# A change to a kernel

A Trainium2 kernel in raw Bass. Each change is traced through the code before it is run; then its result is given, and at the end why.

## The inputs

From the reference program:

~~~python
D_MODEL = 2048
BATCH = 1
SEQ = 256
DEPTH = 1
N_META = 16
CHUNK = 128
Q_BLOCK = 128
RET_HEADS = 8
RET_QK_DIM = 128
RET_V_DIM = 128
MLA_HEADS = 8
MLA_NOPE = 128
MLA_ROPE = 64
MLA_V = 128
MLA_Q_RANK = 512
MLA_KV_RANK = 256
D_MIX = RET_HEADS * RET_V_DIM + MLA_HEADS * MLA_V
IN_SIZES = (RET_HEADS * RET_QK_DIM, RET_HEADS * RET_QK_DIM, RET_HEADS * RET_V_DIM,
            RET_HEADS * RET_V_DIM, MLA_Q_RANK, MLA_KV_RANK, MLA_ROPE)
D_IN = sum(IN_SIZES)
D_FF = 5632
ROPE_THETA = 10000.0
EPS = 1e-6
kernel_name = "hymba_retnet_mla_macaron_sandwich"
_drawn_inputs = setup_inputs
def setup_inputs(seed: int = 0) -> dict:
    key = jax.random.key(seed)
    ks = jax.random.split(key, 24)
    L = DEPTH
    return {
        "x": jax.random.normal(ks[0], (BATCH, SEQ, D_MODEL), jnp.float32),
        "meta_tokens": jax.random.normal(ks[1], (N_META, D_MODEL), jnp.float32),
        "ffn1_pre_norm": _gain(ks[2], (L, D_MODEL)),
        "ffn1_w_gate": _normal(ks[3], (L, D_MODEL, D_FF), D_MODEL),
        "ffn1_w_up": _normal(ks[4], (L, D_MODEL, D_FF), D_MODEL),
        "ffn1_w_down": _normal(ks[5], (L, D_FF, D_MODEL), D_FF),
        "ffn1_post_norm": _gain(ks[6], (L, D_MODEL)),
        "mix_pre_norm": _gain(ks[7], (L, D_MODEL)),
        "w_in": _normal(ks[8], (L, D_MODEL, D_IN), D_MODEL),
        "ret_group_norm": _gain(ks[9], (L, RET_HEADS * RET_V_DIM)),
        "mla_q_norm": _gain(ks[10], (L, MLA_Q_RANK)),
        "mla_w_uq": _normal(ks[11], (L, MLA_Q_RANK, MLA_HEADS * (MLA_NOPE + MLA_ROPE)), MLA_Q_RANK),
        "mla_kv_norm": _gain(ks[12], (L, MLA_KV_RANK)),
        "mla_w_uk": _normal(ks[13], (L, MLA_KV_RANK, MLA_HEADS * MLA_NOPE), MLA_KV_RANK),
        "mla_w_uv": _normal(ks[14], (L, MLA_KV_RANK, MLA_HEADS * MLA_V), MLA_KV_RANK),
        "w_out": _normal(ks[15], (L, D_MIX, D_MODEL), D_MIX),
        "mix_post_norm": _gain(ks[16], (L, D_MODEL)),
        "ffn2_pre_norm": _gain(ks[17], (L, D_MODEL)),
        "ffn2_w_gate": _normal(ks[18], (L, D_MODEL, D_FF), D_MODEL),
        "ffn2_w_up": _normal(ks[19], (L, D_MODEL, D_FF), D_MODEL),
        "ffn2_w_down": _normal(ks[20], (L, D_FF, D_MODEL), D_FF),
        "ffn2_post_norm": _gain(ks[21], (L, D_MODEL)),
    }
def setup_inputs(seed=0):
    import zlib
    import numpy as np
    out = dict(_drawn_inputs(seed))
    spreads = {}
    factors = {'ffn1_pre_norm': 2.695,
     'ffn1_post_norm': 3.858,
     'ret_group_norm': 33.688,
     'mla_q_norm': 8.0,
     'mla_kv_norm': 8.0,
     'mix_post_norm': 11.242,
     'ffn2_pre_norm': 18.984,
     'ffn2_post_norm': 33.92}
    for name, (base, spread) in spreads.items():
        noise = np.random.default_rng([zlib.crc32(name.encode()), seed]).standard_normal(out[name].shape)
        drawn = base * np.exp(spread * noise) if base else spread * noise
        out[name] = __import__('jax').numpy.asarray(drawn.astype(out[name].dtype))
    for name, factor in factors.items():
        out[name] = (out[name] * factor).astype(out[name].dtype)
    return out
~~~

## The kernel

This version passes the check below. Parts that the changes do not touch are left out, as marked.

~~~python
from contextlib import ExitStack
import numpy as np
import concourse.bass as bass
from concourse import mybir
ACT = mybir.ActivationFunctionType
ALU = mybir.AluOpType
AX = mybir.AxisListType
F32 = mybir.dt.float32
F32R = mybir.dt.float32r
P = 128
DM, FF = 2048, 5632
REAL, META = 256, 16
TOK = REAL + META
KC = DM // P
HEADS, DH, ROPE = 8, 128, 64
Q_RANK, KV_RANK = 512, 256
QC, CC = Q_RANK // P, KV_RANK // P
EPS = 1e-6
MLA_SCALE = float(DH + ROPE) ** -0.5
PAIRS = HEADS // 2
UNIT = 2048
SLOTS = 3
SEG = 512
SEGS = FF // SEG
FFN_UNITS = 12 * SEGS
PRE_UNITS = 7
PAIR_UNITS = 11
# ... lines 28 to 33 stand in the diff
C_CQ, C_CKV, C_KR = 4096, 4608, 4864
A_FFN = (0, 4 + 4 * SEGS + 4 + 4 * PAIRS)
A_MIX = 4 + 4 * SEGS
# ... lines 37 to 44 stand in the diff
GAINS = G_KV + CC
def pair_unit(p, j):
    if isinstance(p, int):
        return U_MIX + (j if p == 0 else PAIR_UNITS + 15 * (p - 1) + j)
    raise TypeError("give loops their own base")
def constants():
    pos = np.concatenate([META + np.arange(REAL), np.arange(META)]).astype(np.float32)
    def rope(dim):
        inv = np.float32(10000.0) ** (-np.arange(0, dim, 2, dtype=np.float32) / np.float32(dim))
        ang = (pos[:, None] * inv[None, :]).astype(np.float32)
        c, s = np.cos(ang).T, np.sin(ang).T
        reps = P // dim
        return np.stack([np.concatenate([c, c] * reps), np.concatenate([-s, s] * reps)])
    tri = np.where(np.arange(P)[None, :] <= np.arange(P)[:, None], 0.0, -1e30)
# ... lines 59 to 74 left out
def build(nc, a, out):
    ctx = ExitStack()
    with ctx:
# ... lines 78 to 102 left out
        ckv_hi = sb("ckv_hi", [P, CC, 3 * P], F32R)
        ckv_lo = sb("ckv_lo", [P, CC, 3 * P], F32R)
        cq_hi = sb("cq_hi", [P, QC, REAL], F32R)
        cq_lo = sb("cq_lo", [P, QC, REAL], F32R)
# ... lines 107 to 124 left out
        MIX = TOK + 3 * REAL + 2 * 640 + 2 * 3 * P + 2 * REAL + 2 * TOK + QC * REAL
# ... lines 126 to 132 left out
        keep = carve(mix, 2 * TOK + QC * REAL, 2 * TOK + QC * REAL)[:, 0, :]
        lat_sq = mix[:, TOK + 3 * REAL:TOK + 3 * REAL + 4 * TOK].rearrange("p (a n) -> p a n", n=TOK)
        ckv_f = keep[:, 0:2 * TOK].rearrange("p (a n) -> p a n", n=TOK)
        cq_f = keep[:, 2 * TOK:].rearrange("p (a n) -> p a n", n=REAL)
# ... lines 137 to 142 left out
        bank = [ctx.enter_context(nc.psum_tensor(f"bank{i}", [P, 512], F32)) for i in range(8)]
# ... lines 144 to 150 left out
        lo_ready = sem("lo_ready")
# ... lines 152 to 156 left out
        h_ready = sem("h_ready")
        h_last = sem("h_last")
        post_scaled = sem("post_scaled")
# ... lines 160 to 205 left out
        lat_read = sem("lat_read")
# ... lines 207 to 227 left out
        def split_parts(u0, kind):
            if kind == "kr":
# ... lines 230 to 232 left out
            if kind == "uq":
                src = slot(raw, u0, k=QC, n=QC * 384).rearrange("p k (h n) -> p k h n", h=2)
                hi, lo = (slot(r, u0, k=QC, n=QC * 384) for r in (w_hi, w_lo))
# ... lines 236 to 238 left out
            n = CC * 256 if kind == "ukv" else UNIT
            return [tuple(x[:, u0 % SLOTS, 0:n] for x in (raw, w_hi, w_lo))]
        def pair_kind(j):
            return {8: "uq", 9: "ukv", 10: "ukv"}.get(j, "full")
        kt = {name: a[name].rearrange("(k p) n -> p k n", p=P) for name in
              ("ffn1_w_gate", "ffn1_w_up", "ffn1_w_down", "ffn2_w_gate", "ffn2_w_up",
               "ffn2_w_down", "w_in", "mla_w_uq", "mla_w_uk", "mla_w_uv", "w_out")}
# ... lines 246 to 254 left out
        def _(sp):
            def load(u, u0, halves):
                if not (isinstance(u, int) and u < SLOTS):
                    sp.wait_ge(lo_ready, u - SLOTS + 1)
                for d, s in halves:
                    sp.dma_start(d, s).then_inc(raw_full[u0 % SLOTS], 16)
            def gate_up(u, u0, w, col, kh):
                v = slot(raw, u0, k=8)
                load(u, u0, [(v[:, 4 * i:4 * i + 4, :],
                              kt[w][:, 8 * kh + 4 * i:8 * kh + 4 * i + 4, bass.ds(col, 256)])
                             for i in range(2)])
            def down(u, u0, w, k0, k1, q):
                v = slot(raw, u0, k=4)
                load(u, u0, [(v[:, 2 * i:2 * i + 2, :], kt[w][:, bass.ds(k, 2), q * 512:q * 512 + 512])
                             for i, k in enumerate((k0, k1))])
            def ffn_loads(f, between=None):
# ... lines 271 to 277 stand in the diff
                half(U, U, 0, between)
                half(U + 4, U + 4, 256)
                with sp.Fori(0, SEGS - 1) as i:
                    u0 = U + 8
                    u = sp.snap(i * 12 + u0)
                    col0 = sp.snap(i * SEG + SEG)
                    col1 = sp.snap(i * SEG + SEG + 256)
                    k0 = sp.snap(i * 4)
                    k1 = sp.snap(i * 4 + 2)
                    half(u, u0, col0)
                    for q in range(4):
                        down(u + 4 + q, u0 + 4 + q, dn, k0, k1, q)
                    half(u + 8, u0 + 8, col1)
                for q in range(4):
                    u = U + FFN_UNITS - 4 + q
                    down(u, u, dn, 4 * SEGS - 4, 4 * SEGS - 2, q)
            def pair_loads(u, u0, c256, c384, p2):
                for b, c in enumerate((C_RK, C_RQ, C_RV, C_RG)):
                    for kh in range(2):
                        gate_up(u + 2 * b + kh, u0 + 2 * b + kh, "w_in", c256[c], kh)
                v = slot(raw, u0 + 8, k=QC, n=QC * 384)
# ... lines 299 to 301 left out
                for j, w in enumerate(("mla_w_uk", "mla_w_uv")):
                    v = slot(raw, u0 + 9 + j, k=CC, n=CC * 256)
# ... lines 304 to 312 left out
                    sp.dma_start(x_sb[:, :, cs], a["x"].rearrange("(t p) d -> p t d", p=P)[:, :, cs]).then_inc(x_in[i], 16)
            def beside_first_units(j):
                if j < 2:
                    x_loads(((1, 2), (3,))[j])
                    return
                for name, at0, rows in (("ffn1_post_norm", G_POST[0], KC), ("mix_pre_norm", G_PRE[1], KC),
                                        ("mix_post_norm", G_POST[1], KC), ("ffn2_pre_norm", G_PRE[2], KC),
                                        ("ffn2_post_norm", G_POST[2], KC), ("ret_group_norm", G_RET, HEADS),
                                        ("mla_q_norm", G_Q, QC), ("mla_kv_norm", G_KV, CC)):
                    sp.dma_start(gain_rows[at0:at0 + rows, :],
                                 a[name].rearrange("o (c p) -> (o c) p", p=P)).then_inc(gains_in, 16)
                for t, name in ((rope_ret, "rope_ret"), (rope_mla, "rope_mla"), (mask, "mask")):
                    sp.dma_start(t[:, :, :], a[name].rearrange("t p n -> p t n")).then_inc(tables_in, 16)
# ... lines 326 to 340 stand in the diff
                sp.dma_start(decay, a["decay"][src_p]).then_inc(decay_in, 16)
                sp.dma_start(decay_meta[0:META], a["decay_meta"][src_p]).then_inc(decay_in, 16)
            cols = {c: c for c in (0, C_RK, C_RV, C_RG)}
            pair_loads(U_MIX, U_MIX, cols, 0, 0)
            sp.wait_ge(lat_normed, 2)
            decay_load(0)
            with sp.Fori(0, PAIRS - 1) as i:
                u0 = U_MIX + PAIR_UNITS
                u = sp.snap(i * 15 + u0)
                cols = {c: sp.snap(i * 256 + (256 + c)) for c in (0, C_RK, C_RV, C_RG)}
                c384 = sp.snap(i * 384 + 384)
                p2 = sp.snap(i * 2 + 2)
                k0 = sp.snap(i * 2)
# ... lines 354 to 371 left out
            ffn_loads(1, between=reload)
# ... lines 373 to 379 left out
        def _(pool):
# ... lines 381 to 409 left out
            def add_to_residual(stage, n):
                for c in range(KC):
# ... lines 412 to 414 left out
                    nc.gpsimd.tensor_tensor(h[:, c, 0:n], h[:, c, 0:n], acc_t[:, c, 0:n], ALU.add).then_inc(h_ready, 1)
# ... lines 416 to 426 left out
        def _(act_e):
            def copy(o, i):
                return nc.scalar.activation(o, i, ACT.Copy)
            def split(u, u0, kind="full", filled=0):
                act_e.wait_ge(raw_full[u0 % SLOTS], filled + FILL * (u0 // SLOTS + 1))
                if not (isinstance(u, int) and u < SLOTS):
                    act_e.wait_ge(unit_used, u - SLOTS + 1)
                for src, hi, _ in split_parts(u0, kind):
                    last = copy(hi, src)
                last.then_inc(hi_ready, 1)
# ... lines 437 to 442 left out
            def operand_hi(stage, c, n):
                act_e.wait_ge(h_ready, stage * KC + c + 1)
# ... lines 445 to 464 left out
            def ffn(f, n, tail):
                U = U_FFN[f]
                def silu(ch):
                    for c in range(2):
                        act_e.wait_ge(gate_scaled, ch + c + 1)
                        nc.scalar.activation(sil[:, c, 0:n], sil[:, c, 0:n], ACT.Silu).then_inc(silu_done, 1)
                def act_hi(ch, half):
                    for c in range(2):
                        act_e.wait_ge(act_done, ch + c + 1)
                        copy(dn_hi[:, 2 * half + c, 0:n], act[:, c, 0:n]).then_inc(act_hi_done, 1)
                ch = 44 * f
                for j in range(2 - f, 8):
                    if j == 5:
                        std(4 * f, n)
                    split(U + j + 2, U + j + 2)
                    if j == 5:
                        silu(ch)
                    if j == 6:
                        act_hi(ch, 0)
                        silu(ch + 2)
                    if j == 7:
                        act_hi(ch + 2, 1)
                with act_e.Fori(0, SEGS - 1) as i:
                    u0 = U + 8
                    u = act_e.snap(i * 12 + u0)
                    c0 = act_e.snap(i * 4 + (ch + 4))
                    filled = act_e.snap(i * (12 // SLOTS * FILL))
                    for j in range(12):
                        split(u + (j + 2), u0 + j + 2, filled=filled)
# ... lines 494 to 502 left out
                last_units(2 * f, U + FFN_UNITS - 4, tail)
            def last_units(stage, u, tail, after_first=None):
                n = (TOK, REAL, REAL)[stage]
                nc.scalar.activation(small[:, 15:16], eps, ACT.Sqrt)
                for q in range(4):
                    tail(u + q)
                    if q == 0 and after_first is not None:
# ... lines 510 to 516 left out
            def swap_halves(index, src, n, width):
# ... lines 518 to 520 left out
                for b in range(P // width):
                    o = b ^ 1
                    last = copy(swap[b * width:(b + 1) * width, 0:n], src[o * width:(o + 1) * width, 0:n])
                last.then_inc(swapped, 1)
            def pair_projections(j, u, r0, h0, first):
# ... lines 526 to 539 left out
                if j == 9:
                    for c in range(2):
                        copy(mla_k[:, c, :], bank[(3, 0)[c]][:, 0:TOK]).then_inc(mk_ready, 1)
                    for c in range(2):
                        act_e.wait_ge(v_tr, h0 + c + 1)
                        b = bank[(5, 7)[c]]
                        copy(ret_v[:, c, 0:REAL], b[:, 0:REAL])
                        copy(ret_v[0:META, c, REAL:], b[0:META, REAL:3 * P]).then_inc(v_ready, 1)
            def attention(j, h0, m0):
                if j == 1:
                    for c in range(2):
                        act_e.wait_ge(ret_out, h0 + c + 1)
                        copy(ret_o[:, c, :], bank[4 + 2 * c][:, 0:REAL])
# ... lines 553 to 572 left out
                for t in range(2):
                    act_e.wait_ge(neg_max, hd * 2 + (t + 1))
                    nc.scalar.activation(probs[:, t, :], probs[:, t, :], ACT.Exp, bias=small[:, 4 + t:5 + t],
                                         accum_out=small[:, 6 + t:7 + t]).then_inc(exp_done, 1)
            def probs_copy(hd):
                act_e.wait_ge(probs_tr, hd + 1)
                copy(sc[:, 0, 0:3 * P], bank[5][:, 0:3 * P])
                copy(sc[0:META, 0, 3 * P:640], bank[7][0:META, 0:REAL]).then_inc(probsT_ready, 1)
            def mix_hi_ret(h0, m0, c, dst=dn_hi):
                act_e.wait_ge(ret_f, h0 + c + 1)
                copy(dst[:, c, 0:REAL], ret_o[:, c, :]).then_inc(mix_hi_done, 1)
            def mix_hi_mla(hd, c, dst=dn_hi):
                act_e.wait_ge(mla_out, hd + 1)
                copy(dst[:, 2 + c, 0:REAL], bank[4 + 2 * c][:, 0:REAL]).then_inc(mix_hi_done, 1)
# ... lines 587 to 593 stand in the diff
                    split(UNIT_AT_CHUNK.index(c), UNIT_AT_CHUNK.index(c))
                if c == 0:
                    act_e.wait_ge(gains_ready, 1)
                    residual_in(0)
                if c + 1 < KC:
                    residual_in(c + 1)
                operand_hi(0, c, TOK)
            split(3, 3)
            act_e.wait_ge(x_tr, KC)
            act_e.wait_ge(ones_set, 2)
# ... lines 604 to 610 stand in the diff
                for c in range(tiles):
                    act_e.wait_ge(lat_read, before + c + 1)
                    nc.scalar.activation(lat_sq[:, c, 0:n], f[:, c, 0:n], ACT.Square).then_inc(lat_sqd, 1)
            def latent_std(index, rank, n):
                act_e.wait_ge(lat_ms, index + 1)
                nc.scalar.activation(rstd[:, 0:n], bank[7][:, 0:n], ACT.Sqrt, bias=eps, scale=1.0 / rank).then_inc(lat_std, 1)
            def latent_hi(before, tiles, n, f, dst):
                for c in range(tiles):
                    act_e.wait_ge(lat_normed, before + c + 1)
                    copy(dst[:, c, 0:n], f[:, c, 0:n]).then_inc(lat_hi_done, 1)
            for j in range(1, PRE_UNITS):
# ... lines 622 to 629 stand in the diff
                    latent_square(0, CC, TOK, ckv_f)
            act_e.wait_ge(spilled, 16)
            for j in range(PAIR_UNITS):
                u = U_MIX + j
                split(u + 2, u + 2, kind=pair_kind(j + 2))
                if j == 1:
                    latent_std(0, KV_RANK, TOK)
                    latent_square(CC, QC, REAL, cq_f)
                    latent_hi(0, CC, TOK, ckv_f, ckv_hi)
                if j == 3:
                    latent_std(1, Q_RANK, REAL)
                    latent_hi(CC, QC, REAL, cq_f, cq_hi)
                pair_projections(j, U_MIX, 1, 0, True)
            def pair_projection_units(u, u0, h0, h1, r0, filled):
                for j in range(PAIR_UNITS):
# ... lines 645 to 648 left out
                    split(u + (j + 2), u0 + j + 2, kind=pair_kind(j + 2), filled=filled)
# ... lines 650 to 652 left out
            with act_e.Fori(0, PAIRS - 2) as i:
# ... lines 654 to 660 left out
                for j in range(PAIR_UNITS, 15):
                    split(u + (j + 2), u0 + j + 2, kind=pair_kind(j + 2), filled=filled)
# ... lines 663 to 665 left out
            split(v + 2, v + 2)
            attention(1, h0, 0)
            split(v + 3, v + 3)
            exps(h0)
            split(v + 4, v + 4)
# ... lines 671 to 674 left out
            split(v + 5, v + 5)
# ... lines 676 to 678 left out
            last_units(1, v + 4, lambda u: split(u + 2, u + 2), lambda: mix_hi_mla(h0 + 1, 1, hn_hi))
            residual_operand(2, REAL)
            last = U_ALL - 1
            def tail2(u):
                if u + 2 <= last:
                    split(u + 2, u + 2)
            ffn(1, REAL, tail2)
            for b in range(4):
                for t in range(2):
                    act_e.wait_ge(out_tr, 2 * b + t + 1)
                    copy(raw[:, t, b * 512:(b + 1) * 512], bank[4 * t + b][:, :]).then_inc(out_ready, 1)
        @block.tensor
        def _(pe):
            mm = nc.tensor.matmul
            def keep_warm(b, count):
                for _ in range(count):
                    mm(b[:, 0:P], ones[:, :], ones[:, :], start=True, stop=True)
# ... lines 696 to 699 left out
            def first_unit(u, u0, kh, banks, n, fine, after=None):
                pe.wait_ge(lo_ready, u + 1)
                wh, wl = slot(w_hi, u0, k=8), slot(w_lo, u0, k=8)
                last = None
                for k in range(8):
                    kk = 8 * kh + k
                    pe.wait_ge(hn_ready, fine + kk + 1)
                    for c in range(2):
                        cs = slice(c * P, (c + 1) * P)
                        last = mm3(bank[banks[c]][:, 0:n], wh[:, k, cs], wl[:, k, cs],
                                   hn_hi[:, kk, 0:n], hn_lo[:, kk, 0:n], kk == 0, kk == KC - 1)
                    if k == 7:
                        last.then_inc(unit_used, 1)
                    if after is not None:
                        after(kk)
            def proj_unit(u, u0, kh, banks, n, between=None):
                pe.wait_ge(lo_ready, u + 1)
                wh, wl = slot(w_hi, u0, k=8), slot(w_lo, u0, k=8)
                last = None
                for c in range(2):
                    if c == 1 and between is not None:
                        between()
                    for k in range(8):
                        kk = 8 * kh + k
                        cs = slice(c * P, (c + 1) * P)
                        last = mm3(bank[banks[c]][:, 0:n], wh[:, k, cs], wl[:, k, cs],
                                   hn_hi[:, kk, 0:n], hn_lo[:, kk, 0:n], kk == 0, kk == KC - 1)
                last.then_inc(unit_used, 1)
            def down_unit(u, u0, first_bank, n, dn=(dn_hi, dn_lo), phases=(((0, 1, 2, 3), None),), tiles=False,
# ... lines 729 to 732 left out
                for ks, before in phases:
                    for i in order:
                        if before is not None:
# ... lines 736 to 754 left out
            def feature_sum(norm, n):
                if norm % 2 == 0:
                    pe.wait_ge(ssq_ready, norm + 1)
                    sum_term(norm, n, ssq, True, True).then_inc(ms_done, 1)
                    return
                for k in (1, 2):
                    pe.wait_ge(squared, KC * norm + 12 + k + 1)
                    sum_term(norm, n, tmp[:, k, :], False, False)
                pe.wait_ge(ssq_ready, norm + 1)
                sum_term(norm, n, ssq, False, False)
                pe.wait_ge(squared, KC * norm + KC)
                sum_term(norm, n, tmp[:, 3, :], False, True).then_inc(ms_done, 1)
            def sum_term(norm, n, src, start, stop):
                for t, (t0, t1) in enumerate(token_tiles(n)):
# ... lines 769 to 772 left out
                def before(i):
                    if i == 3:
                        pe.wait_ge(squared, KC * norm + 13)
                        sum_term(norm, n, tmp[:, 0, :], True, False)
                return before
            def spread_factor(norm, n):
                pe.wait_ge(diag_done, norm + 1)
                for t0, t1 in token_tiles(n):
                    last = mm(sum_bank(norm)[:, t0:t1], ones[0:t1 - t0, :], rstd[0:t1 - t0, t0:t1], start=t0 == 0,
                              stop=True, skip_group_check=True)
                last.then_inc(spread, 1)
            def ffn(f, n, after=None):
                U = U_FFN[f]
# ... lines 786 to 796 stand in the diff
                    if j == 5:
                        if f == 0:
                            pe.wait_ge(gains_ready, 2)
# ... lines 800 to 806 stand in the diff
                    u = pe.snap(i * 12 + u0)
                    c0 = pe.snap(i * 4 + (ch + 4))
                    a0 = pe.snap(i * 4 + A)
                    for j in range(4):
                        if j == 0:
                            pe.wait_ge(gate_scaled, c0 - 2)
                            pe.wait_ge(acc_ready, a0)
                        if j == 2:
                            pe.wait_ge(act_done, c0 - 2)
                        proj_unit(u + j, u0 + j, j % 2, ((0, 1), (2, 3))[j // 2], n)
                    for q in range(4):
                        if q == 0:
                            pe.wait_ge(act_ready, c0 - 2)
# ... lines 820 to 828 left out
                    for j in range(4):
                        if j == 0:
                            pe.wait_ge(acc_ready, a0 + 3)
                        proj_unit(u + (8 + j), u0 + 8 + j, j % 2, ((4, 5), (6, 7))[j // 2], n)
                a0 = A + 4 * (SEGS - 1)
                pe.wait_ge(act_ready, ch + 42)
                for q in range(4):
                    if q == 1:
                        pe.wait_ge(gate_scaled, ch + 44)
                        pe.wait_ge(act_done, ch + 44)
                    pe.wait_ge(acc_ready, a0 + max(q - 1, 0))
                    u = U + FFN_UNITS - 4 + q
                    down_unit(u, u, last_banks(2 * f, q), n, tiles=q == 3,
                              phases=halves((act_ready, ch + 44)) if q == 0 else WHOLE if q < 3 else
                              (((0, 1, 2, 3), first_square(4 * f + 1, n)),))
            def pair_projections(j, u, u0, r0, h0, p0):
                if j < 8:
# ... lines 846 to 851 left out
                    proj_unit(u + j, u0 + j, j % 2, b, n)
                if j == 8:
                    pe.wait_ge(lo_ready, u + 9)
                    pe.wait_ge(vT_ready, h0 + 2)
                    pe.wait_ge(lat_ready, CC + QC)
                    wh, wl = (slot(r, u0 + 8, k=QC, n=QC * 384) for r in (w_hi, w_lo))
                    last = None
                    for c in range(3):
                        if c == 2:
                            pe.wait_ge(rg_scaled, h0 + 2)
                        for k in range(QC):
                            cs = slice(c * P, (c + 1) * P)
                            last = mm3(bank[c][:, 0:REAL], wh[:, k, cs], wl[:, k, cs], cq_hi[:, k, :], cq_lo[:, k, :],
                                       k == 0, k == QC - 1)
# ... lines 866 to 874 left out
                if j == 9:
                    pe.wait_ge(lo_ready, u + 10)
                    wh, wl = (slot(r, u0 + 9, k=CC, n=CC * 256) for r in (w_hi, w_lo))
                    last = None
                    for c in range(2):
                        if c == 1:
                            pe.wait_ge(mq_ready, h0 + 1)
                        for k in range(CC):
                            cs = slice(c * P, (c + 1) * P)
                            last = mm3(bank[(3, 0)[c]][:, 0:TOK], wh[:, k, cs], wl[:, k, cs],
                                       ckv_hi[:, k, 0:TOK], ckv_lo[:, k, 0:TOK], k == 0, k == CC - 1)
                    last.then_inc(unit_used, 1)
                if j == 10:
                    pe.wait_ge(lo_ready, u + 11)
                    wh, wl = (slot(r, u0 + 10, k=CC, n=CC * 256) for r in (w_hi, w_lo))
                    last = None
                    for r in range(3):
# ... lines 892 to 899 left out
                        for k in range(CC):
                            last = mm3(o, ckv_hi[:, k, ts], ckv_lo[:, k, ts], wh[:, k, :], wl[:, k, :],
                                       k == 0, k == CC - 1)
# ... lines 903 to 951 left out
                tr(bank[5][:, 0:P], probs[:, 0, 0:P], ident[:, :])
                tr(bank[5][:, P:REAL], probs[:, 1, 0:P], ident[:, :])
                tr(bank[5][:, REAL:3 * P], probs[:, 1, P:REAL], ident[:, :])
                tr(bank[7][0:META, 0:P], probs[:, 0, REAL:TOK], ident[:, :])
                tr(bank[7][0:META, P:REAL], probs[:, 1, REAL:TOK], ident[:, :]).then_inc(probs_tr, 1)
            def mla_o(h0, c):
                pe.wait_ge(probsT_ready, h0 + c + 1)
                pe.wait_ge(ret_std, h0 + c + 1)
                cs = slice(c * P, (c + 1) * P)
                values(bank[4 + 2 * c], (mla_v[:, 0, cs], mla_v[:, 1, cs]), mla_v[0:META, 2, cs],
                       sc[:, 0, :]).then_inc(mla_out, 1)
            pe.wait_ge(ones_set, 2)
            keep_warm(bank[1], 9)
# ... lines 965 to 971 stand in the diff
                    pe.wait_ge(h_ready, c - X_AHEAD + 1)
                cs = slice(c * P, (c + 1) * P)
                for t in range(2):
# ... lines 975 to 1004 stand in the diff
                    last = mm(bank[7][:, 0:n], ones[:, :], lat_sq[:, c, 0:n], start=(c == 0), stop=(c == tiles - 1))
                last.then_inc(lat_ms, 1)
            for j in range(PAIR_UNITS):
                if j == 0:
                    pe.wait_ge(lat_read, CC)
                if j == 1:
                    pe.wait_ge(r_kept, 2)
                    latent_sum(0, CC, TOK)
                if j == 2:
                    pe.wait_ge(rotated, 1)
                    pe.wait_ge(lat_read, CC + 2)
                if j == 3:
                    pe.wait_ge(lat_std, 1)
                    latent_sum(CC, QC, REAL)
                pair_projections(j, U_MIX, U_MIX, 1, 0, 0)
            STAGE = {0: 1, 1: 2, 3: 3, 4: 4, 6: 5, 9: 6}
            def pair_projection_units(u, u0, h0, h1, r0, r1, p1, a0):
                pe.wait_ge(acc_ready, a0 - 1)
                attention(0, h0, r0, p1)
                for j in range(PAIR_UNITS):
                    if j == 0:
                        pe.wait_ge(acc_ready, a0)
                        pe.wait_ge(mk_ready, h0 + 2)
                        pe.wait_ge(mv_ready, p1)
                    pair_projections(j, u, u0, r1, h1, p1)
                    if j in STAGE:
                        attention(STAGE[j], h0, r0, p1)
# ... lines 1032 to 1096 left out
            feature_sum(3, REAL)
            keep_warm(bank[6], 5)
            spread_factor(3, REAL)
            keep_warm(bank[6], 10)
            ffn(1, REAL)
            feature_sum(5, REAL)
            keep_warm(bank[2], 5)
            spread_factor(5, REAL)
            for b in range(4):
                for i in range(4):
# ... lines 1107 to 1109 left out
                    else:
                        pe.wait_ge(h_ready, 3 * KC + c + 1 - c // 3)
# ... lines 1112 to 1118 left out
        def _(dve):
            tt, stt, ts = nc.vector.tensor_tensor, nc.vector.scalar_tensor_tensor, nc.vector.tensor_scalar
            class Own:
                n, turn, per = 0, None, 0
                def wait(self):
                    dve.wait_ge(dve_step, self.n if self.turn is None else self.turn * self.per + self.n)
# ... lines 1125 to 1128 left out
            def split(u, u0, kind="full"):
                dve.wait_ge(hi_ready, u + 1)
                for src, hi, lo in split_parts(u0, kind):
                    last = tt(lo, src, hi.bitcast(F32), ALU.subtract)
                last.then_inc(lo_ready, 1)
            def add_group(u, q, ready, n, first_bank=None):
# ... lines 1135 to 1137 left out
                for i in range(4):
                    c = 4 * q + i
                    b = bank[(4 * (1 - q % 2) if first_bank is None else first_bank) + i][:, 0:n]
# ... lines 1141 to 1176 left out
            def post_norm(stage, n, split_third=None):
                dve.wait_ge(spread, 2 * stage + 2)
                LAG = 2
                for c in range(KC + LAG):
                    if c < KC:
                        g = G_POST[stage] + c
                        stt(out=acc_t[:, c, 0:n], in0=acc_t[:, c, 0:n], scalar=gains[:, g:g + 1],
                            in1=sum_bank(2 * stage + 1)[:, 0:n], op0=ALU.mult, op1=ALU.mult).then_inc(post_scaled, 1)
                    if stage == 2 and 0 < c < KC and by_dve(c - 1):
                        dve.wait_ge(post_scaled, 2 * KC + c)
                        tt(h[:, c - 1, 0:n], h[:, c - 1, 0:n], acc_t[:, c - 1, 0:n], ALU.add).then_inc(h_last, 1)
                    if c >= LAG and stage < 2:
                        operand_lo(stage + 1, c - LAG, n)
                    if c == 8 and split_third is not None:
                        split_third()
# ... lines 1192 to 1197 left out
            def ffn(f, n, tail):
                U = U_FFN[f]
                ch = 44 * f
                A = A_FFN[f] + 4
                def gate_scale(u, c0, first_bank):
                    dve.wait_ge(unit_used, u + 1)
                    for c in range(2):
                        if not (isinstance(c0, int) and c0 + c < 2):
                            dve.wait_ge(act_done, c0 + c - 1)
                        tt(sil[:, c, 0:n], bank[first_bank + c][:, 0:n], r_pre[:, 0:n], ALU.mult).then_inc(gate_scaled, 1)
# ... lines 1208 to 1212 left out
                        tt(act[:, c, 0:n], bank[first_bank + c][:, 0:n], r_pre[:, 0:n], ALU.mult).then_inc(up_scaled, 1)
                    for c in range(2):
                        dve.wait_ge(silu_done, c0 + c + 1)
                        dve.wait_ge(up_scaled, c0 + c + 1)
                        tt(act[:, c, 0:n], sil[:, c, 0:n], act[:, c, 0:n], ALU.mult).then_inc(act_done, 1)
                def act_lo(c0, half):
                    for c in range(2):
                        dve.wait_ge(act_hi_done, c0 + c + 1)
                        k = 2 * half + c
                        tt(dn_lo[:, k, 0:n], act[:, c, 0:n], dn_hi[:, k, 0:n].bitcast(F32), ALU.subtract).then_inc(act_ready, 1)
                for j in range(2 - f, 8):
                    if j == 5:
                        token_factor(4 * f, n)
# ... lines 1226 to 1232 stand in the diff
                        gate_scale(U + 5, ch + 2, 4)
                    if j == 7:
                        up_times(U + 7, ch + 2, 6)
                        act_lo(ch + 2, 1)
                with dve.Fori(0, SEGS - 1) as i:
                    u0 = U + 8
                    u = dve.snap(i * 12 + u0)
                    c0 = dve.snap(i * 4 + (ch + 4))
                    a0 = dve.snap(i * 4 + A)
                    for j in range(12):
                        split(u + (j + 2), u0 + j + 2)
                        if j == 1:
                            gate_scale(u + 1, c0, 0)
# ... lines 1246 to 1251 left out
                        if j == 9:
                            gate_scale(u + 9, c0 + 2, 4)
# ... lines 1254 to 1256 left out
                last_units(2 * f, U + FFN_UNITS - 4, tail)
            def rotate(index, src, n, table, dst, factor=None):
# ... lines 1259 to 1263 left out
                if factor is not None:
# ... lines 1265 to 1342 left out
            def mla_lo(h0, p0, c, hi=dn_hi, lo=dn_lo):
                dve.wait_ge(mix_hi_done, p0 * 4 + (c + 3))
                tt(lo[:, 2 + c, 0:REAL], bank[4 + 2 * c][:, 0:REAL], hi[:, 2 + c, 0:REAL].bitcast(F32), ALU.subtract).then_inc(mix_ready, 1)
            dve.wait_ge(gains_tr, 1)
            nc.vector.tensor_copy(gains[:, 0:KC], bank[0][:, 0:KC]).then_inc(gains_ready, 1)
            dve.wait_ge(gains_ready, 1)
            for c in range(KC):
                if c in UNIT_AT_CHUNK:
                    split(UNIT_AT_CHUNK.index(c), UNIT_AT_CHUNK.index(c))
                operand_lo(0, c, TOK)
            split(3, 3)
            dve.wait_ge(gains_tr, 2)
            ts(gains[:, G_POST[0]:G_POST[0] + KC], bank[7][:, G_POST[0]:G_POST[0] + KC], 0.5, None, ALU.mult)
            ts(gains[:, G_POST[2]:G_POST[2] + KC], bank[7][:, G_POST[2]:G_POST[2] + KC], 0.5, None, ALU.mult)
# ... lines 1357 to 1365 stand in the diff
                dve.wait_ge(unit_used, u + 1)
                for c in range(tiles):
                    tt(f[:, before + c, 0:n], bank[banks[c]][:, 0:n], r_pre[:, 0:n], ALU.mult).then_inc(lat_read, 1)
            def latent_norm(index, before, tiles, n, f, gain, hi, lo):
                dve.wait_ge(lat_std, index + 1)
                own.step(nc.vector.reciprocal(rstd[:, 0:n], rstd[:, 0:n]))
                own.wait()
                for c in range(tiles):
                    stt(out=f[:, c, 0:n], in0=f[:, c, 0:n], scalar=gains[:, gain + c:gain + c + 1],
                        in1=rstd[:, 0:n], op0=ALU.mult, op1=ALU.mult).then_inc(lat_normed, 1)
                for c in range(tiles):
                    dve.wait_ge(lat_hi_done, before + c + 1)
                    tt(lo[:, c, 0:n], f[:, c, 0:n], hi[:, c, 0:n].bitcast(F32), ALU.subtract).then_inc(lat_ready, 1)
            for j in range(1, PRE_UNITS):
# ... lines 1380 to 1391 stand in the diff
                    latent_read(U_PRE + 6, 2, 2, REAL, (5, 6), cq_f)
            own.wait()
            dve.wait_ge(spilled, 16)
            for j in range(PAIR_UNITS):
                u = U_MIX + j
                if j == 10:
                    values_out(U_MIX)
                split(u + 2, u + 2, kind=pair_kind(j + 2))
                if j == 1:
                    latent_norm(0, 0, CC, TOK, ckv_f, G_KV, ckv_hi, ckv_lo)
                if j == 3:
                    latent_norm(1, CC, QC, REAL, cq_f, G_Q, cq_hi, cq_lo)
                pair_projections(j, U_MIX, 1, 0, 0)
            def pair_projection_units(u, u0, h0, h1, r0, p0):
                for j in range(PAIR_UNITS):
                    if j == 10:
                        attention(j, h0, p0)
                        values_out(u)
                    split(u + (j + 2), u0 + j + 2, kind=pair_kind(j + 2))
# ... lines 1411 to 1413 left out
            with dve.Fori(0, PAIRS - 2) as i:
# ... lines 1415 to 1423 left out
                for q in range(4):
                    j = PAIR_UNITS + q
                    split(u + (j + 2), u0 + j + 2, kind=pair_kind(j + 2))
# ... lines 1427 to 1443 left out
            split(v + 2, v + 2)
# ... lines 1445 to 1447 left out
            split(v + 3, v + 3)
# ... lines 1449 to 1451 left out
            split(v + 4, v + 4)
# ... lines 1453 to 1463 left out
            split(v + 5, v + 5)
            split(v + 6, v + 6)
# ... lines 1466 to 1468 left out
            last_units(1, U_FFN[1] - 4, lambda u: split(u + 2, u + 2))
            post_norm(1, REAL, lambda: split(U_FFN[1] + 2, U_FFN[1] + 2))
            def tail(u):
                if u + 2 < U_ALL:
                    split(u + 2, u + 2)
            ffn(1, REAL, tail)
            post_norm(2, REAL)
_INS = ["x", "meta_tokens", "ffn1_pre_norm", "ffn1_w_gate", "ffn1_w_up", "ffn1_w_down",
        "ffn1_post_norm", "mix_pre_norm", "w_in", "ret_group_norm", "mla_q_norm", "mla_w_uq",
        "mla_kv_norm", "mla_w_uk", "mla_w_uv", "w_out", "mix_post_norm", "ffn2_pre_norm",
        "ffn2_w_gate", "ffn2_w_up", "ffn2_w_down", "ffn2_post_norm"]
def kernel(**inputs):
# ... lines 1481 to 1491 left out
    for name, x in arrays.items():
        aps[name[3:]] = nc.dram_tensor(name, x.shape, mybir.dt.from_np(x.dtype), kind="ExternalInput").ap()
    out = nc.dram_tensor("out_dram", (REAL, DM), F32, kind="ExternalOutput").ap()
# ... lines 1495 to 1497 left out
~~~

## The check

Each version is built for the chip and then run in the instruction-level simulator with its race detector on. The run must end, and the outputs must be finite and agree with the reference within bounds. A version can fail by a data race, a semaphore race, a deadlock, NaN or inf, wrong values, a read of memory that it has not written, or a refusal by the build. The simulator fills memory that was never written with NaN and refuses most reads of bytes that still belong to an earlier tile.

## Change 1, to the kernel above

~~~diff
--- before.py
+++ after.py
@@ -28,6 +28,7 @@
 OUT_UNITS = 4
 U_FFN = (0, FFN_UNITS + PRE_UNITS + PAIRS * (PAIR_UNITS + OUT_UNITS))
 U_PRE = FFN_UNITS
+U_KR = U_PRE + 4
 U_MIX = U_PRE + PRE_UNITS
 U_ALL = U_FFN[1] + FFN_UNITS
 C_RQ, C_RK, C_RV, C_RG = 0, 1024, 2048, 3072
@@ -37,8 +38,8 @@
 A_DONE = tuple(a + 4 + 4 * (n - 1) for a, n in ((A_FFN[0], SEGS), (A_MIX, PAIRS), (A_FFN[1], SEGS)))
 POOL_OUT = (14, 38, 62)
 TILES = (0, 18, 21)
-X_AHEAD = 6
-UNIT_AT_CHUNK = (1, 7, 12)
+X_AHEAD = 4
+UNIT_AT_CHUNK = (1, 6, 11)
 G_PRE, G_POST = (0, 2 * KC, 4 * KC), (KC, 3 * KC, 5 * KC)
 G_RET = 6 * KC
 G_Q, G_KV = G_RET + HEADS, G_RET + HEADS + QC
@@ -271,7 +272,10 @@
                 g, up, dn = (f"ffn{f + 1}_w_{x}" for x in ("gate", "up", "down"))
                 U = U_FFN[f]
                 def half(u, u0, col, between=None):
-                    for j, (w, kh) in enumerate(((g, 0), (g, 1), (up, 0), (up, 1))):
+                    parts = ((g, 0), (g, 1), (up, 0), (up, 1))
+                    if between is not None:
+                        parts = ((g, 0), (up, 0), (g, 1), (up, 1))
+                    for j, (w, kh) in enumerate(parts):
                         gate_up(u + j, u0 + j, w, col, kh)
                         if between is not None and j < 3:
                             between(j)
@@ -326,15 +330,14 @@
             x_loads((0,))
             ffn_loads(0, between=beside_first_units)
             for kh in range(2):
-                gate_up(U_PRE + kh, U_PRE + kh, "w_in", C_CKV, kh)
-            u = U_PRE + 2
+                gate_up(U_PRE + 2 * kh, U_PRE + 2 * kh, "w_in", C_CKV, kh)
+                gate_up(U_PRE + 2 * kh + 1, U_PRE + 2 * kh + 1, "w_in", C_CQ, kh)
+            u = U_KR
             v = slot(raw, u, k=KC, n=KC * ROPE)
             load(u, u, [(v[:, 8 * i:8 * i + 8, :], kt["w_in"][:, 8 * i:8 * i + 8, C_KR:C_KR + ROPE])
                         for i in range(2)])
-            for b in range(2):
-                for kh in range(2):
-                    u = U_PRE + 3 + 2 * b + kh
-                    gate_up(u, u, "w_in", C_CQ + 256 * b, kh)
+            for kh in range(2):
+                gate_up(U_PRE + 5 + kh, U_PRE + 5 + kh, "w_in", C_CQ + 256, kh)
             sp.wait_ge(h_ready, 2 * KC)
             sp.dma_start(spill, hT[:, :]).then_inc(spilled, 16)
             def decay_load(src_p):
@@ -587,7 +590,7 @@
             act_e.dma_start(ident[:, :], a["ident"]).then_inc(consts_in, 16)
             def residual_in(c):
                 act_e.wait_ge(x_tr, c + 1)
-                copy(h[:, c, :], bank[2 + c % X_AHEAD][:, 0:TOK]).then_inc(h_ready, 1)
+                copy(h[:, c, :], bank[4 + c % X_AHEAD][:, 0:TOK]).then_inc(h_ready, 1)
             act_e.dma_start(gain_rows[0:KC, :], a["ffn1_pre_norm"].rearrange("o (c p) -> (o c) p", p=P)).then_inc(consts_in, 16)
             for c in range(KC):
                 if c in UNIT_AT_CHUNK:
@@ -604,7 +607,7 @@
             for c in range(KC):
                 square_residual(c, TOK)
             def tail1(u):
-                split(u + 2, u + 2, kind="kr" if u + 2 == U_PRE + 2 else "full")
+                split(u + 2, u + 2)
             ffn(0, TOK, tail1)
             residual_operand(1, TOK)
             def latent_square(before, tiles, n, f):
@@ -622,8 +625,8 @@
                 u = U_PRE + j
                 if j == 5:
                     std(2, TOK)
-                split(u + 2, u + 2)
-                if j == 2:
+                split(u + 2, u + 2, kind="kr" if u + 2 == U_KR else "full")
+                if u == U_KR:
                     act_e.wait_ge(unit_used, u + 1)
                     swap_halves(0, bank[2], TOK, 32)
                 if j == 5:
@@ -786,11 +789,12 @@
                 ch = 44 * f
                 A = A_FFN[f] + 4
                 for j in range(8):
-                    banks = ((0, 1), (2, 3), (4, 5), (6, 7))[j // 2]
-                    if j < 2:
-                        first_unit(U + j, U + j, j, banks, n, 2 * KC * f, after if f == 0 else None)
+                    banks = ((0, 1), (2, 3), (0, 1), (2, 3), (4, 5), (4, 5), (6, 7), (6, 7))[j]
+                    kh = (0, 0, 1, 1, 0, 1, 0, 1)[j]
+                    if j in (0, 2):
+                        first_unit(U + j, U + j, kh, banks, n, 2 * KC * f, after)
                         continue
-                    if j == 2 and f == 0:
+                    if j == 3 and f == 0:
                         pe.wait_ge(gains_in, 16 * 8)
                         pe.wait_ge(h_ready, KC)
                         nc.tensor.transpose(bank[7][:, 0:GAINS], gain_rows, ident[0:GAINS, 0:GAINS]).then_inc(gains_tr, 1)
@@ -800,7 +804,7 @@
                         feature_sum(4 * f, n)
                     if j == 6:
                         pe.wait_ge(r_kept, 2 * f + 1)
-                    proj_unit(U + j, U + j, j % 2, banks, n,
+                    proj_unit(U + j, U + j, kh, banks, n,
                               between=(lambda: spread_factor(4 * f, n)) if j == 5 else None)
                 with pe.Fori(0, SEGS - 1) as i:
                     u0 = U + 8
@@ -965,7 +969,7 @@
             pe.wait_ge(consts_in, 32)
             nc.tensor.transpose(bank[0][:, 0:KC], gain_rows[0:KC, :], ident[0:KC, 0:KC]).then_inc(gains_tr, 1)
             def transpose_x(c):
-                b = bank[2 + c % X_AHEAD]
+                b = bank[4 + c % X_AHEAD]
                 if c % 4 == 0:
                     pe.wait_ge(x_in[c // 4], 32 if c == 0 else 16)
                 if c >= X_AHEAD:
@@ -975,30 +979,28 @@
                     nc.tensor.transpose(b[:, t * P:(t + 1) * P], x_sb[:, t, cs], ident[:, :])
                 nc.tensor.transpose(b[:, REAL:TOK], meta_sb[:, cs], ident[0:META, 0:META]).then_inc(x_tr, 1)
             for c in range(X_AHEAD):
-                if c == 4:
-                    keep_warm(bank[1], 6)
                 transpose_x(c)
-            keep_warm(bank[1], 12)
+            keep_warm(bank[1], 22)
             pe.wait_ge(gains_ready, 1)
             ffn(0, TOK, after=lambda kk: transpose_x(kk + X_AHEAD) if kk + X_AHEAD < KC else None)
             feature_sum(1, TOK)
             keep_warm(bank[2], 6)
             spread_factor(1, TOK)
             keep_warm(bank[2], 10)
-            for j in range(2):
-                first_unit(U_PRE + j, U_PRE + j, j, (0, 1), TOK, KC)
-            u = U_PRE + 2
+            for kh in range(2):
+                first_unit(U_PRE + 2 * kh, U_PRE + 2 * kh, kh, (0, 1), TOK, KC)
+                proj_unit(U_PRE + 2 * kh + 1, U_PRE + 2 * kh + 1, kh, (3, 4), REAL)
+            u = U_KR
             pe.wait_ge(lo_ready, u + 1)
             wh, wl = slot(w_hi, u, k=KC), slot(w_lo, u, k=KC)
             for k in range(KC):
                 last = mm3(bank[2][:, 0:TOK], wh[:, k, :], wl[:, k, :], hn_hi[:, k, :], hn_lo[:, k, :],
                            k == 0, k == KC - 1)
             last.then_inc(unit_used, 1)
-            for j in range(4):
-                if j == 2:
-                    feature_sum(2, TOK)
-                proj_unit(U_PRE + 3 + j, U_PRE + 3 + j, j % 2, ((3, 4), (5, 6))[j // 2], REAL,
-                          between=(lambda: spread_factor(2, TOK)) if j == 2 else None)
+            feature_sum(2, TOK)
+            for kh in range(2):
+                proj_unit(U_PRE + 5 + kh, U_PRE + 5 + kh, kh, (5, 6), REAL,
+                          between=(lambda: spread_factor(2, TOK)) if kh == 0 else None)
             def latent_sum(before, tiles, n):
                 for c in range(tiles):
                     pe.wait_ge(lat_sqd, before + c + 1)
@@ -1226,7 +1228,7 @@
                     split(U + j + 2, U + j + 2)
                     if j == 5:
                         pre_norm(4 * f, n)
-                        gate_scale(U + 1, ch, 0)
+                        gate_scale(U + 2, ch, 0)
                         up_times(U + 3, ch, 2)
                     if j == 6:
                         act_lo(ch, 0)
@@ -1357,9 +1359,9 @@
             nc.vector.tensor_copy(gains[:, G_PRE[1]:G_POST[2]], bank[7][:, G_PRE[1]:G_POST[2]])
             nc.vector.tensor_copy(gains[:, G_RET:GAINS], bank[7][:, G_RET:GAINS]).then_inc(gains_ready, 1)
             def tail1(u):
-                split(u + 2, u + 2, kind="kr" if u + 2 == U_PRE + 2 else "full")
+                split(u + 2, u + 2)
             ffn(0, TOK, tail1)
-            post_norm(0, TOK, lambda: split(U_PRE + 2, U_PRE + 2, kind="kr"))
+            post_norm(0, TOK, lambda: split(U_PRE + 2, U_PRE + 2))
             dve.wait_ge(pad_zero, 2)
             dve.wait_ge(tables_in, 48)
             def latent_read(u, before, tiles, n, banks, f):
@@ -1380,12 +1382,12 @@
                 u = U_PRE + j
                 if j == 5:
                     token_factor(2, TOK)
-                split(u + 2, u + 2)
+                split(u + 2, u + 2, kind="kr" if u + 2 == U_KR else "full")
                 if j == 5:
                     pre_norm(2, TOK)
-                    latent_read(U_PRE + 1, 0, CC, TOK, (0, 1), ckv_f)
+                    latent_read(U_PRE + 2, 0, CC, TOK, (0, 1), ckv_f)
                     rotate(0, bank[2], TOK, rope_mla, mla_kr, r_pre)
-                    latent_read(U_PRE + 4, 0, 2, REAL, (3, 4), cq_f)
+                    latent_read(U_PRE + 3, 0, 2, REAL, (3, 4), cq_f)
                     for t in range(2):
                         own.step(tt(rope_ret[:, t, :], rope_ret[:, t, :], r_pre[:, :], ALU.mult))
                 if j == 6:
~~~

### Trace

1. The hunks in order.
 - `U_KR = U_PRE + 4` is new (136, slot 1).
 - `X_AHEAD` goes from 6 to 4, and `UNIT_AT_CHUNK` to (1, 6, 11).
 - SP loads the first half of each FFN as gate 0, up 0, gate 1, up 1.
 - SP loads the pre units as ckv 0, cq 0, ckv 1, cq 1, kr, cq' 0, cq' 1.
 - ACT's `residual_in` reads `bank[4 + c % 4]`.
 - ACT's `tail1` splits plainly, "kr" moves to `U_KR`, and `swap_halves` moves to that unit.
 - PE's `ffn` gets new banks and `kh` per unit, `first_unit` at j = 0 and 2, and the gains transpose at j = 3.
 - PE transposes x into banks 4 to 7, with 22 warm-up matmuls in bank 1.
 - PE's pre units put `proj_unit(..., kh, (3, 4), REAL)` between the two ckv units.
 - DVE renames units: gate at U+2, ckv at U_PRE+2, cq at U_PRE+3, kr at `U_KR`.

2. Do the loaded weights match what PE multiplies? SP's `parts` give units 0 to 3 as g0, up0, g1, up1. PE's banks are (0,1), (2,3), (0,1), (2,3) with kh 0, 0, 1, 1. Units 4 to 7 keep g0, g1, up0, up1 on (4,5), (4,5), (6,7), (6,7). Both FFNs pass a `between` (`beside_first_units`, `reload`), so both use the new order, as PE does. `gate_scale(U + 2, ch, 0)` waits for gate's second half, and `up_times(U + 3, ch, 2)` follows it. These match.

3. Does the shorter x pipeline deadlock? PE transposes chunks 0 to 3; `after(kk)` then transposes kk+4 once `h_ready >= kk+1`.
 - ACT at c=0 copies residuals 0 and 1; at c=1 it splits unit 0, so PE can start it.
 - Unit 0 runs kk 0 to 7 and transposes chunks 4 to 11. At c=6 ACT splits unit 1 and then needs `x_tr` 8, which comes after kk=3.
 - At c=10, `residual_in(11)` needs `x_tr` 12, which comes after kk=7.
 - At c=11, `split(2, 2)` precedes `residual_in(12)`. That residual needs transpose 12, issued after kk=8 in unit 2, which needs `lo_ready` 3. DVE also splits unit 2 at c=11, before `operand_lo(11)`, so the chain advances.
 - The last is transpose 15 after kk=11. Unit 3's split needs `unit_used` 1, which comes from unit 0. No cycle.

4. Bank reuse there: transpose 4 writes bank 4 after `h_ready` 1, when ACT has copied chunk 0. The gains transpose into bank 7 waits for `h_ready` KC, after chunk 15's copy. Unit 1 writes banks 2 and 3, which no x transpose now touches. Its kk 0 to 7 were all awaited in unit 0. Bank 0's first gains are read before `gains_ready` 1, which PE awaits. Closed.

5. Are the "kr" splits consistent? ACT and DVE at j=2 both split U_PRE+4 as "kr". U_PRE+2 is now plain in DVE's `post_norm` lambda and in ACT's `tail1`. ACT's call with u = U_PRE lies in omitted lines, but the removed condition in `tail1` matches only that call. ACT at j=4 waits for `unit_used` U_KR+1 before it swaps from bank 2. PE needs `lo_ready` U_KR+1 for it, given by DVE at j=2. `latent_read` at U_PRE+2, +3 and +6 awaits each final unit. Counts agree.

6. Is anything still reading bank 3 or 4 when the early cq unit starts? In the old order, first units on banks (0,1) consumed all 16 operand chunks; bank 2 and then (3,4) came afterwards. Now `first_unit(U_PRE, ..., 0, (0, 1))` awaits only `hn_ready` KC+8 before PE goes to `proj_unit(U_PRE + 1, ..., (3, 4), REAL)`. That unit waits only for `lo_ready`, satisfied by the split made in `last_units`.
 Meanwhile DVE runs `post_norm(0)`, whose 16 steps read `in1=sum_bank(2 * stage + 1)[:, 0:n]`. With `LAG = 2`, `operand_lo(1, 7)` follows the step for c=9; steps c = 10 to 15 come after it and still read `sum_bank(1)`. Which bank is that?

7. The body of `sum_bank` is left out, but printed lines restrict it.
 - In the last segment q=0 starts after `act_ready` ch+42, while the second half's banks 4 to 7 are still being read; q=1 alone adds the waits for `gate_scaled` and `act_done` ch+44. So q=0 is in banks 0 to 3, and with waits `a0 + max(q-1, 0)` the groups alternate: q=2 in 0 to 3, q=3 in 4 to 7.
 - `first_square` writes `sum_term(norm, n, tmp[:, 0, :], True, False)` inside q=3, before i=3, after 13 squares. By then only banks 0 to 3 and the first bank of q=3, bank 4, have been drained.
 - `keep_warm(bank[2], ...)` runs with start=True between the sum and its spread, and again just after the spread, so bank 2 is excluded.
 - The unchanged first ckv unit writes banks 0 and 1 at `hn_ready` KC+1, while `post_norm` still reads the sum. The passing code therefore excludes 0 and 1.
 What remains is bank 3 or bank 4, exactly the pair the new early unit writes.

8. Could another wait protect it? `proj_unit` has `pe.wait_ge(lo_ready, u + 1)` and nothing on `post_scaled` or a later `hn_ready`; its `between` is None. The wait for `hn_ready` KC+16 is in the second ckv unit, after this one on PE. PE's c=0 writes bank 3 for 256 columns over all partitions, and c=1 writes bank 4. DVE reads 272 columns of the spread factor over all partitions. The Trainium skill's PSUM page says that a TensorE write and a VectorE read of one bank and quadrant at once is a collision, and that the hardware does not arbitrate it. Nothing orders DVE's steps 10 to 15 against these matmuls. The overwrite would also corrupt the scale of the late chunks.

9. Does FFN 2 have the same problem? Its unit 1 now writes banks 2 and 3 during `post_norm(1)`. There the warm-up uses bank 6, which suggests the opposite half for `sum_bank(3)`; its definition and stage 1's `last_banks` are left out. No finding here.

10. Weighing: loads, splits, renamed units and the shorter x pipeline hold. The early cq unit writes the bank pair that by elimination contains the live post-norm factor, and only eight operand chunks gate it. The overlap is expected on every ordinary schedule, before any output can be compared. The forecast is a data race in PSUM; the remaining doubt is the unprinted body of `sum_bank`.

Verdict before the run: it fails with a data race (chance of passing: 14 in 100).

### Result

The version failed with a data race.

~~~text
PsumBankConflict: PSUM bank conflict (core 0): PE WRITE(bank3) and the earlier DVE READ(bank3) both use PSUM bank 3, partitions 0-31, and nothing orders them: the earlier instruction is DVE instruction #544 and engine PE is only synchronized with DVE instructions through #541.
Prior Instruction I-8002 : DVE TensorScalarPtr out=[dt.float32@acc_set+2992:[[4352, 128], [1, 272]]] in=[dt.float32@acc_set+2992:[[4352, 128], [1, 272]], dt.float32@gains_set+27:[[110, 128], [1, 1]], dt.float32@bank3_set:[[512, 128], [1, 272]]] op0=AluOpType.mult reverse0=False op1=AluOpType.mult reverse1=False apply_transpose=False is_tensor_scalar_addr=False is_scalar_tensor_tensor=True is_tensor_tensor_scan=False negate_second_output=False  update:S[post_scaled]++1
Current Instruction I-3666 :  PE Matmult wait:S[lo_ready]>=134 out=[dt.float32@bank3_set:[[512, 128], [1, 256]]] in=[dt.float32r@hn_hi_set:[[4352, 128], [1, 256]], dt.float32r@w_hi_set+2048:[[6144, 128], [1, 128]]] start_tensor_calc=True stop_tensor_calc=False tile_size=(128, 128) tile_position=(0, 0) 
~~~

## Trying a fix

Steps 6 to 8 found this. The message's `lo_ready` 134 is unit U_PRE+1 = 133, whose c=0 matmul writes bank3; DVE #544 is a `post_norm(0)` multiply reading bank3, with PE synchronized only through #541. PE must await all 16 stage-0 `post_scaled` increments.

~~~diff
--- before.py
+++ after.py
@@ -990,4 +990,5 @@
             for kh in range(2):
                 first_unit(U_PRE + 2 * kh, U_PRE + 2 * kh, kh, (0, 1), TOK, KC)
+                pe.wait_ge(post_scaled, KC)
                 proj_unit(U_PRE + 2 * kh + 1, U_PRE + 2 * kh + 1, kh, (3, 4), REAL)
             u = U_KR
~~~

`post_scaled` reaches KC only after the sixteenth multiply has read bank 3. DVE's multiplies need the already issued spread, and its split at c=8 needs only earlier units, so no cycle appears. Stage-1 increments come after this wait. The reordered loads and the early cq unit stay. The remaining risk is a hidden conflict later, chiefly FFN 2's early unit in banks 2 and 3, where `sum_bank(3)` likely lies in the other half. Chance of passing: 85 in 100.

The patched version passed the check.

The pass confirms that the added wait orders the early cq unit after the bank 3 reads; the patched version was not run on a chip. At `kh` 1 the wait is already met. It gives up the unit's overlap with the late `post_norm(0)` multiplies, so of that loop only the last `operand_lo` steps can still run beside it. "PE must await" is too strict: the unit needs a wait only while it writes bank 3, and a wait for `hn_ready` KC + 16 there would order it too, since `operand_lo(1, 15)` follows the last multiply. The forecast on `sum_bank(3)` guessed at left-out lines; no conflict showed there.

## Why change 1 failed

An operand count releases a bank only if every read of the bank comes before the counted increment. `hn_ready` KC + 8 does not do this for `sum_bank(1)`. Before the change both `first_unit` calls ran before any pre unit wrote banks 3 and 4, and the second awaited all 16 chunks; `operand_lo(1, 15)` follows the last multiply in `post_norm(0)`. A run on a chip could go wrong too: by the PSUM page that step 8 names, such a collision raises `PSUM_COLLISION` and can spoil the read.

The trace in hindsight. Step 6 found the unordered write, and step 8 showed that no wait covers it. Step 7 got to "bank 3 or bank 4" by elimination, with `sum_bank` left out; the message settles it as bank 3. Its exclusion of banks 0 and 1 leaned on the passing code, and its q=3 drain order on omitted lines. The doubt that step 9 left about FFN 2 was not settled by the failure; the patched version keeps those FFN banks and passed. Step 6's count holds: the steps for c = 10 to 15 follow `operand_lo(1, 7)`, and the message's `gains_set+27` is `G_POST[0]` + 11, chunk 11, among them.

To carry over. When a matmul unit is moved ahead of work that used to await every operand chunk, list what the producing engine still reads in PSUM after the chunks that the moved unit really waits for, and compare the banks.
